# Overlapping the last residual adds, the final RMSNorm and the output stores with the end of the layer-1 PEER phase

A Trainium2 kernel in raw Bass, reviewed for correctness before it was run.

## The reference

~~~python
import math
import jax, jax.numpy as jnp
from jax import lax
import numpy as np
D_MODEL = 1024
BATCH = 1
SEQ = 512
DEPTH = 2
N_MIXERS = 2
N_CONV = (DEPTH + 1) // 2
N_ATTN = DEPTH // 2
CONV_WIDTH = 31
N_HEADS = 16
HEAD_DIM = D_MODEL // N_HEADS
BLOCK_Q = 128
PEER_HEADS = 8
PEER_DQ = 256
PEER_DQH = PEER_DQ // 2
N_KEYS = 128
N_EXPERTS = N_KEYS * N_KEYS
PEER_TOPK = 16
PEER_CHUNK = 128
ADA_CHUNKS = 6
EPS = 1e-6
kernel_name = 'hybrid_conv_stickbreak_peer_adaln'
def _rmsnorm(x, g):
    x32 = x.astype(jnp.float32)
    y = x32 * lax.rsqrt(jnp.mean(x32 * x32, axis=-1, keepdims=True) + EPS)
    return y.astype(x.dtype) * g
def _layernorm(x, g, b):
    x32 = x.astype(jnp.float32)
    mu = jnp.mean(x32, axis=-1, keepdims=True)
    var = jnp.mean(jnp.square(x32 - mu), axis=-1, keepdims=True)
    y = (x32 - mu) * lax.rsqrt(var + EPS)
    return y.astype(x.dtype) * g + b
def _conformer_conv(h, w_in, b_in, w_dw, b_dw, ln_g, ln_b, w_out, b_out):
    a, gate = jnp.split(h @ w_in + b_in, 2, axis=-1)
    u = a * jax.nn.sigmoid(gate)
    u = lax.conv_general_dilated(
        u, w_dw[:, None, :], window_strides=(1,),
        padding=[(CONV_WIDTH - 1, 0)],
        dimension_numbers=('NWC', 'WIO', 'NWC'),
        feature_group_count=D_MODEL) + b_dw
    u = jax.nn.silu(_layernorm(u, ln_g, ln_b))
    return u @ w_out + b_out
def _stick_breaking_attention(h, w_qkv, w_o):
    B, S, _ = h.shape
    qkv = (h @ w_qkv).reshape(B, S, 3, N_HEADS, HEAD_DIM)
    q = jnp.transpose(qkv[:, :, 0], (0, 2, 1, 3))
    k = jnp.transpose(qkv[:, :, 1], (0, 2, 1, 3))
    v = jnp.transpose(qkv[:, :, 2], (0, 2, 1, 3))
    scale = 1.0 / math.sqrt(HEAD_DIM)
    outs = []
    for blk in range(S // BLOCK_Q):
        q0 = blk * BLOCK_Q
        kend = q0 + BLOCK_Q
        qb = q[:, :, q0:kend]
        kb = k[:, :, :kend]
        vb = v[:, :, :kend]
        z = jnp.einsum('bhqd,bhkd->bhqk', qb, kb).astype(jnp.float32) * scale
        t_idx = q0 + jnp.arange(BLOCK_Q)[:, None]
        s_idx = jnp.arange(kend)[None, :]
        mask = s_idx < t_idx
        log_beta = jax.nn.log_sigmoid(z)
        log_1m = jnp.where(mask, -jax.nn.softplus(z), 0.0)
        log_w = log_beta + lax.cumsum(log_1m, axis=3, reverse=True) - log_1m
        a = jnp.where(mask, jnp.exp(log_w), 0.0).astype(vb.dtype)
        outs.append(jnp.einsum('bhqk,bhkd->bhqd', a, vb))
    o = jnp.concatenate(outs, axis=2)
    o = jnp.transpose(o, (0, 2, 1, 3)).reshape(B, S, N_HEADS * HEAD_DIM)
    return o @ w_o
def _peer(h, w_q, sub_keys, u_tab, v_tab):
    B, S, D = h.shape
    T = B * S
    hf = h.reshape(T, D)
    q = (hf @ w_q).reshape(T, PEER_HEADS, 2, PEER_DQH)
    s = jnp.einsum('thcd,hcnd->thcn', q, sub_keys).astype(jnp.float32)
    top_s, top_i = lax.top_k(s, PEER_TOPK)
    cand = (top_s[:, :, 0, :, None] + top_s[:, :, 1, None, :]).reshape(
        T, PEER_HEADS, PEER_TOPK * PEER_TOPK)
    best_s, best_c = lax.top_k(cand, PEER_TOPK)
    i1 = jnp.take_along_axis(top_i[:, :, 0], best_c // PEER_TOPK, axis=-1)
    i2 = jnp.take_along_axis(top_i[:, :, 1], best_c % PEER_TOPK, axis=-1)
    experts = i1 * N_KEYS + i2
    gates = jax.nn.softmax(best_s, axis=-1).astype(h.dtype)
    n_chunk = T // PEER_CHUNK
    hk = PEER_HEADS * PEER_TOPK
    xs = hf.reshape(n_chunk, PEER_CHUNK, D)
    es = experts.reshape(n_chunk, PEER_CHUNK, hk)
    gs = gates.reshape(n_chunk, PEER_CHUNK, hk)
    def chunk(args):
        xc, ec, gc = args
        u_sel = u_tab[ec]
        act = jax.nn.gelu(jnp.einsum('tkd,td->tk', u_sel, xc), approximate=False) * gc
        return jnp.einsum('tk,tkd->td', act, v_tab[ec])
    y = lax.map(chunk, (xs, es, gs))
    return y.reshape(B, S, D)
def setup_inputs(seed: int = 0) -> dict:
    key = jax.random.key(seed)
    ks = jax.random.split(key, 24)
    D = D_MODEL
    n = jax.random.normal
    f = jnp.float32
    inv = D ** -0.5
    return {
        'x': n(ks[0], (BATCH, SEQ, D), f),
        'c': n(ks[1], (BATCH, D), f),
        'ada_w': n(ks[2], (DEPTH, D, ADA_CHUNKS * D), f) * (0.5 * inv),
        'ada_b': n(ks[3], (DEPTH, ADA_CHUNKS * D), f) * 0.01,
        'norm_mix_g': 1.0 + 0.02 * n(ks[4], (DEPTH, D), f),
        'norm_ffn_g': 1.0 + 0.02 * n(ks[5], (DEPTH, D), f),
        'cv_w_in': n(ks[6], (N_CONV, D, 2 * D), f) * inv,
        'cv_b_in': n(ks[7], (N_CONV, 2 * D), f) * 0.01,
        'cv_w_dw': n(ks[8], (N_CONV, CONV_WIDTH, D), f) * CONV_WIDTH ** -0.5,
        'cv_b_dw': n(ks[9], (N_CONV, D), f) * 0.01,
        'cv_ln_g': 1.0 + 0.02 * n(ks[10], (N_CONV, D), f),
        'cv_ln_b': n(ks[11], (N_CONV, D), f) * 0.01,
        'cv_w_out': n(ks[12], (N_CONV, D, D), f) * inv,
        'cv_b_out': n(ks[13], (N_CONV, D), f) * 0.01,
        'sb_w_qkv': n(ks[14], (N_ATTN, D, 3 * N_HEADS * HEAD_DIM), f) * inv,
        'sb_w_o': n(ks[15], (N_ATTN, N_HEADS * HEAD_DIM, D), f) * (N_HEADS * HEAD_DIM) ** -0.5,
        'pk_w_q': n(ks[16], (DEPTH, D, PEER_HEADS * PEER_DQ), f) * inv,
        'pk_keys': n(ks[17], (DEPTH, PEER_HEADS, 2, N_KEYS, PEER_DQH), f) * PEER_DQH ** -0.5,
        'pk_u': n(ks[18], (DEPTH, N_EXPERTS, D), f) * inv,
        'pk_v': n(ks[19], (DEPTH, N_EXPERTS, D), f),
        'final_g': 1.0 + 0.02 * n(ks[20], (D,), f),
    }
def reference(x, c, ada_w, ada_b, norm_mix_g, norm_ffn_g, cv_w_in, cv_b_in, cv_w_dw,
              cv_b_dw, cv_ln_g, cv_ln_b, cv_w_out, cv_b_out, sb_w_qkv, sb_w_o,
              pk_w_q, pk_keys, pk_u, pk_v, final_g):
    c_act = jax.nn.silu(c)
    for i in range(DEPTH):
        mod = (c_act @ ada_w[i] + ada_b[i])[:, None, :]
        sh1, sc1, g1, sh2, sc2, g2 = jnp.split(mod, ADA_CHUNKS, axis=-1)
        h = _rmsnorm(x, norm_mix_g[i]) * (1.0 + sc1) + sh1
        j = i // N_MIXERS
        if i % N_MIXERS == 0:
            m = _conformer_conv(h, cv_w_in[j], cv_b_in[j], cv_w_dw[j], cv_b_dw[j],
                                cv_ln_g[j], cv_ln_b[j], cv_w_out[j], cv_b_out[j])
        else:
            m = _stick_breaking_attention(h, sb_w_qkv[j], sb_w_o[j])
        x = x + g1 * m
        h = _rmsnorm(x, norm_ffn_g[i]) * (1.0 + sc2) + sh2
        x = x + g2 * _peer(h, pk_w_q[i], pk_keys[i], pk_u[i], pk_v[i])
    return _rmsnorm(x, final_g)
_drawn_inputs = setup_inputs
def setup_inputs(seed=0):
    import zlib
    import numpy as np
    out = dict(_drawn_inputs(seed))
    spreads = {}
    factors = {'norm_mix_g': 2.736,
     'cv_b_in': 4.221,
     'cv_b_dw': 3.205,
     'cv_ln_g': 2.922,
     'cv_ln_b': 4.126,
     'cv_b_out': 3.014,
     'final_g': 2.939}
    for name, (base, spread) in spreads.items():
        noise = np.random.default_rng([zlib.crc32(name.encode()), seed]).standard_normal(out[name].shape)
        drawn = base * np.exp(spread * noise) if base else spread * noise
        out[name] = __import__('jax').numpy.asarray(drawn.astype(out[name].dtype))
    for name, factor in factors.items():
        out[name] = (out[name] * factor).astype(out[name].dtype)
    return out
~~~

## The kernel before

This version passed the check below.

Parts that the change does not touch are left out, as marked.

~~~python
from contextlib import ExitStack, contextmanager
import concourse.bass as bass
from concourse import mybir
F32 = mybir.dt.float32
I32 = mybir.dt.int32
U32 = mybir.dt.uint32
ALU = mybir.AluOpType
ACT = mybir.ActivationFunctionType
AX = mybir.AxisListType
P = 128
D = 1024
SEQ = 512
DEPTH = 2
KB = D // P
TILES = SEQ // P
HALF = 2 * P
WIDTH = 31
HEADS = 16
HD = D // HEADS
PAIRS = HEADS // 2
PH = 8
NK = 128
TOPK = 16
PICKS = PH * TOPK
MANY, FEW = 4, 4
CAND = MANY * TOPK + (TOPK - MANY) * FEW
assert (MANY + 1) * (FEW + 1) > TOPK
EPS = 1e-6
LOWEST = -3.0e38
NC = 256
CHUNK = KB * NC
UR = 8
VR = 4
BATCH = 8
BATCHES = PICKS // BATCH
ROUNDS = 2
ROUND = NK // ROUNDS
GROUP = 8
GROUPS = HALF // GROUP
SPARE = 2
QUAD = 4
PER_BATCH = NK // (2 * BATCHES)
COLS = {}
# ... lines 44 to 48 left out
N_COLS = _at
ADA_CHUNKS = 6 * D // NC
STRIP = 32
STRIPS = P // STRIP
NOW = 8
QKV = [kind * 4 + j for j in range(4) for kind in range(3)]
AHEAD = (4, 8)
AMID = (5, 9)
REST = [_i for _i in QKV if _i not in AHEAD + AMID]
FIRST = 6
CHAIN = ([("glu", 0, h, i) for h in range(2) for i in range(8)] +
# ... lines 60 to 65 left out
NUMBER = {_c: _n for _n, _c in enumerate(CHAIN)}
LATE, SPARES = 6, 6
BESIDE = ({("glu", 0, 0, _i): [(0, _n) for _n in range(NOW + max(2 * _i - 2, 0), NOW + max(2 * _i, 1))] for _i in range(1, 8)} |
# ... lines 69 to 71 left out
AHEAD_AT = NUMBER["qkv", 1, 1, AHEAD[0]]
ADA = [_a for _c in CHAIN for _a in BESIDE.get(_c, ())]
OF_ADA = {_a: _n for _n, _a in enumerate(ADA)}
# ... lines 75 to 105 left out
def build(nc, a, out):
    with ExitStack() as ctx:
        def sb(name, shape, dt=F32):
            return ctx.enter_context(nc.sbuf_tensor(name, shape, dt))
        def ps(name):
            return ctx.enter_context(nc.psum_tensor(name, [P, 512], F32))
        def sem(name):
            return ctx.enter_context(nc.semaphore(name))
# ... lines 114 to 176 left out
        columns_of = [h_t, h_w]
        keys_t = region[:, 0:4096].rearrange("p (k t) -> p k t", k=KB)
        values = region[:, 4096:8192].rearrange("p (t n) -> p t n", t=TILES)
        q_t = region[:, 8192:10240].rearrange("p (k t) -> p k t", k=KB)
        room = [[region[:, 10240 + i * 2048:10240 + (i + 1) * 2048] for i in range(3)],
                [r.rearrange("p r n -> p (r n)") for r in (u_rows[:, 2:4, :], v_rows[:, 0:2, :], u_rows[:, 4:6, :])]]
        beta_of, stay_of = ([r[i].rearrange("p (e t n) -> p e t n", e=2, t=2) for r in room] for i in (0, 2))
        a_t_of = [r[1].rearrange("p (e j q) -> p e j q", e=2, q=HALF) for r in room]
        PAST = WIDTH - 1
        LONG = PAST + SEQ
        u_t = region[:, 0:KB * LONG].rearrange("p (k t) -> p k t", k=KB)
        c_ts = [region[:, 4336 + i * 2048:6384 + i * 2048].rearrange("p (k t) -> p k t", k=KB) for i in range(2)]
        ln_rstd = region[:, 8432:8688]
        b_out_row = region[0:1, 8704:9728]
        c_sq = region[:, 12800:14848].rearrange("p (k t) -> p k t", k=KB)
        final_row = region[:, 0:1024]
        rank_room = [region[:, 10240:12288], u_rows[:, 2:4, :].rearrange("p r n -> p (r n)")]
        chosen_of = [r[:, 1024:].rearrange("p (k n) -> p k n", k=TOPK) for r in rank_room]
        gates_0 = region[:, SPARE * HALF:].rearrange("p (i t) -> p i t", t=HALF)
        gates_1 = region[:, 0:ROUND * HALF].rearrange("p (q i r) -> p q i r", i=ROUND, r=QUAD)
        out_e = [ps(f"out_e{i}") for i in range(4)]
        acc = [ps("acc0"), ps("acc1")]
        mid = [ps("mid0"), ps("mid1")]
        turned = [acc[0], acc[1], mid[1]]
        UNITS = 2 * HEADS
        AFTER = FIRST
        PROJECTED = ((0, 1), (2,), (3, 4), (5,), (6, 7), (8,), (), ())
        def keys_seen(tt):
# ... lines 205 to 237 left out
        v_in = [sem(f"v_in{i}") for i in range(VR)]
        u_used, v_used = sem("u_used"), sem("v_used")
        dots_ready, gelu_ready, acts_ready, x_dense, x_gather = map(
            sem, ("dots_ready", "gelu_ready", "acts_ready", "x_dense", "x_gather"))
        utab_in = [sem(f"utab_in{i}") for i in range(2)]
        vtab_in = [sem(f"vtab_in{i}") for i in range(2)]
        picks_t_full, picks_t_ready, hots_ready, hots_marked, hots_weighed, gates_full, gates_ready = map(
            sem, ("picks_t_full", "picks_t_ready", "hots_ready", "hots_marked", "hots_weighed", "gates_full", "gates_ready"))
        e_dots_full, e_gelu_ready, e_act_ready, vtab_used = map(
            sem, ("e_dots_full", "e_gelu_ready", "e_act_ready", "vtab_used"))
        act_steps, dve_steps, pool_steps = sem("act_steps"), sem("dve_steps"), sem("pool_steps")
        pool_waits_met, dve_waits_met = sem("pool_waits_met"), sem("dve_waits_met")
        last_root_ready, out_ready, stored = sem("last_root_ready"), sem("out_ready"), sem("stored")
        LAST = (2, 3, 0, 1)
        CREDIT = 2
        U_CREDIT, V_CREDIT = BATCH, BATCH
        def full(stage, l, h, i):
            return NUMBER[stage, l, h, i] + 1
        def free(stage, l, h, i):
            return CREDIT + NUMBER[stage, l, h, i] + 1
        def half_no(l, h):
            return 2 * l + h
        def norm_no(l, h, which, tt):
            return ((l * 2 + which) * 2 + (1 - h if l and not which else h)) * 2 + tt
        def normed_rows(h, which, tt):
            return h_rows[:, tt, :] if which and h else xn
        N_NORMS = 4 * 2 * DEPTH
        PK = {(l, h): half_no(l, h) * 8 for l in range(DEPTH) for h in range(2)}
        quarters = [slice(0, KB // 2), slice(KB // 2, KB)]
        block = ctx.enter_context(nc.Block())
        def dense_no(l, g, i=0):
            return (l * ROUNDS + g) * ROUND + i
        @block.sync
        def _(sp):
# ... lines 272 to 274 left out
            def load(n):
                stage, l, h, i = CHAIN[n]
                if (stage, l, h) == ("qkv", 1, 1) and i in AHEAD:
                    sp.wait_ge(vtab_used, l * NK - 1 + n % 2)
                elif n >= 2:
                    sp.wait_ge(acc_full, n - 1)
# ... lines 281 to 283 left out
            def load_ada(l, i):
                n = OF_ADA[l, i]
                sp.wait_ge(*((ada_used, n - 1) if n >= 2 else (now_used, NOW)))
                sp.dma_start(ada_slots[n % 2], src["ada", l][i, :, :]).then_inc(ada_in[n % 2], 16)
            def load_late():
# ... lines 289 to 294 left out
            def tables(l):
# ... lines 296 to 300 left out
                for s in range(2):
                    if l == 0:
                        sp.wait_ge(late_used, LATE - 1 + s)
                    else:
                        sp.wait_ge(acc_full, len(CHAIN) - 1 + (len(CHAIN) + s) % 2)
                    u_in_(s, s)
                    v_in_(s, s)
                sp.wait_ge(e_dots_full, dense_no(l, 0) + 1)
                u_in_(2, 0)
                def pair(i, more):
                    for s in range(2):
                        n = i * 2 + s + dense_no(l, 0)
                        if s == 0 or more:
                            sp.wait_ge(e_dots_full, n)
                            u_in_(i * 2 + (s + 1), 1 - s)
                        sp.wait_ge(vtab_used, n - 1)
                        v_in_(i * 2 + s, s)
                with sp.Fori(1, NK // 2 - 1) as i:
                    pair(i, True)
                pair(NK // 2 - 1, False)
            def load_x(h):
                sp.dma_start(x[:, 2 * h:2 * h + 2, :], a["x"][h * HALF:(h + 1) * HALF, :].rearrange("(t p) d -> p t d", p=P)
                             ).then_inc(x_in[h], 16)
            for i in range(NOW):
                sp.dma_start(now[i], a["ada0"][i, :, :]).then_inc(now_in[i], 16)
                if i == 1:
                    sp.dma_start(ada_bias[:, :], a["ada_b"][0, :].rearrange("(i n) -> i n", n=NC)).then_inc(bias_in, 16)
                if i == 3:
                    load_x(0)
            for n in range(len(CHAIN)):
                load(n)
# ... lines 332 to 339 left out
                if at == ("glu", 0, 1, 4):
                    sp.wait_ge(ada_full, 2)
                    sp.dma_start(ada_bias[:, :], a["ada_b"][1, :].rearrange("(i n) -> i n", n=NC)).then_inc(bias_in, 16)
                if at[:3] == ("pk", 0, 1) and at[3] < SPARES:
                    sp.dma_start(spare_slots[at[3]], a["ada1"][ADA_CHUNKS - LATE - SPARES + at[3], :, :]).then_inc(spare_in[at[3]], 16)
                if n + 1 == AHEAD_AT:
                    load_late()
                    tables(0)
                if at == ("qkv", 1, 0, QKV[5]):
                    sp.wait_ge(u_used, 2 * PICKS + U_CREDIT)
                    sp.dma_start(sub_keys, a["keys1"]).then_inc(keys_in, 16)
            tables(1)
            sp.wait_ge(e_act_ready, DEPTH * NK)
            sp.dma_start(final_row, a["final_g"].partition_broadcast(P)).then_inc(final_in, 16)
            for n, t in enumerate(LAST):
                sp.wait_ge(out_ready, n + 1)
                sp.dma_start(out[t * P:(t + 1) * P, :], x[:, t, :]).then_inc(stored, 16)
            sp.wait_ge(stored, 16 * TILES)
        @block.gpsimd
        def _(pool):
            steps = Steps(pool, pool_steps, pool_waits_met)
            steps(nc.gpsimd.memset(ident[:, :], 0.0))
            steps(nc.gpsimd.affine_select(out=ident[:, :], in_=ident[:, :], compare_op=ALU.not_equal, fill=1.0,
                                          base=0, pattern=[[-1, P]], channel_multiplier=1))
            steps(nc.gpsimd.memset(keep_past[:, :], 1.0))
            steps(nc.gpsimd.affine_select(out=keep_past[:, :], in_=keep_past[:, :], compare_op=ALU.is_gt, fill=0.0,
                                          base=0, pattern=[[-1, P]], channel_multiplier=1))
            steps(nc.gpsimd.memset(not_past[:, :], 0.0))
            steps(nc.gpsimd.affine_select(out=not_past[:, :], in_=not_past[:, :], compare_op=ALU.is_gt, fill=1.0,
                                          base=0, pattern=[[-1, P]], channel_multiplier=1))
            steps(nc.gpsimd.iota(iota16[:, :], pattern=[[1, TOPK]], base=0, channel_multiplier=0,
                                 allow_small_or_imprecise_dtypes=True))
            steps(nc.gpsimd.memset(ones_mean[:, :], 1.0 / D))
            steps(nc.gpsimd.iota(iota_keys[:, :], pattern=[[1, NK]], base=0, channel_multiplier=0,
                                 allow_small_or_imprecise_dtypes=True))
            nc.gpsimd.memset(eps_col[:, :], EPS).then_inc(consts_ready, 1)
            pool.sem_inc(u_used, U_CREDIT)
            pool.sem_inc(v_used, V_CREDIT)
            def stage_indices(q, b, par, dst):
                steps(nc.gpsimd.tensor_copy(idx_now[:, dst, par, :], pick_idx[:, q % 2, bass.ds(b * BATCH, BATCH)]))
            def u_row(q, b, par, r):
                pool.wait_ge(u_used, (b + q * BATCHES) * BATCH + (r + 1 + U_CREDIT - UR))
                steps.apart()
                nc.gpsimd.indirect_dma_start(u_rows[:, r, :], None, a["pk_u"], bass.IndirectOffsetOnAxis(
                    ap=idx_now[:, 0, par, r:r + 1], axis=0)).then_inc(u_in[r], 16)
            def v_row(q, b, par, r):
                pool.wait_ge(v_used, (b + q * BATCHES) * BATCH + (r + 1 + V_CREDIT - VR))
                steps.apart()
                nc.gpsimd.indirect_dma_start(v_rows[:, r % VR, :], None, a["pk_v"], bass.IndirectOffsetOnAxis(
                    ap=idx_now[:, 1, par, r:r + 1], axis=0)).then_inc(v_in[r % VR], 16)
            def indices(q, b, par, dst):
                pool.wait_ge(*((u_used, (b + q * BATCHES) * BATCH + (1 + U_CREDIT - BATCH)) if dst == 0 else
                               (v_used, (b + q * BATCHES) * BATCH + (1 + V_CREDIT - BATCH))))
                steps.apart()
# ... lines 394 to 402 left out
            def look_up(l, h, head):
# ... lines 404 to 406 left out
                here = slice(head * TOPK, (head + 1) * TOPK)
                pool.wait_ge(found, number + 1)
                steps(copy(top_f[:, :, :, :], top_i[:, number % 3]))
                for tc in range(4):
# ... lines 411 to 423 left out
                last.then_inc(looked_up, 1)
                pool.wait_ge(looked_up, number + 1)
            def mask_past(pair):
                for e in range(2):
                    for tt in range(2):
                        pool.wait_ge(sigs_ready, UNITS + 4 * pair + 2 * e + tt + 1)
                        n = keys_seen(tt)
                        for rows, fill in ((stay_of, 1.0), (beta_of, 0.0)):
# ... lines 432 to 435 left out
            for q in range(2 * DEPTH):
                if q % 2 == 0:
                    l = q // 2
                    for h in range(2):
                        for head in range(PH):
                            if (l, h, head) == (1, 0, AFTER):
                                for pair in range(PAIRS):
                                    mask_past(pair)
                            look_up(l, h, head)
                    pool.wait_ge(scores_full, PK[l, 1] + 8)
                    indices(q, 0, 0, 0) if q else stage_indices(q, 0, 0, 0)
                    for r in range(BATCH):
                        u_row(q, 0, 0, r)
                with steps.loop(BATCHES // 2 - 1, 4) as i:
                    for par in range(2):
                        both(q, i * 2 + par, par, (q, i * 2 + (par + 1)))
                both(q, BATCHES - 2, 0, (q, BATCHES - 1))
                both(q, BATCHES - 1, 1, (q + 1, 0) if q % 2 == 0 else None)
        @block.tensor
        def _(pe):
            pe.sem_inc(acc_free, CREDIT)
            pe.sem_inc(scores_ready, CREDIT)
            pe.sem_inc(gates_ready, CREDIT)
            pe.sem_inc(gates_full, CREDIT)
            pe.wait_ge(consts_ready, 1)
            def chunk_in(stage, l, h, i):
                n, m = NUMBER[stage, l, h, i], NUMBER[stage, l, h, i]
                pe.wait_ge(weights_in[n % 2], 16 * (n // 2 + 1))
                pe.wait_ge(acc_free, m + 1)
                return weights[:, n % 2, :], acc[m % 2]
            def by_token(stage, l, h, i, lhs, bias=None):
                w, to = chunk_in(stage, l, h, i)
                for tt in range(2):
                    if bias is not None:
                        nc.tensor.matmul(to[:, tt * NC:(tt + 1) * NC], ones_row[0:1, :], bias[0:1, i * NC:(i + 1) * NC],
                                         start=True, stop=False)
# ... lines 472 to 513 left out
            def beside(stage, l, h, i):
                for layer, n in BESIDE.get((stage, l, h, i), ()):
                    at = OF_ADA[layer, n]
                    pe.wait_ge(ada_in[at % 2], 16 * (at // 2 + 1))
                    ada_chunk(n, ada_slots[at % 2], out_e[1 - layer], n == (0 if layer else NOW)).then_inc(ada_used, 1)
            def ada_bias_in(part, to):
                pe.wait_ge(bias_in, 32 if part == 2 else 16)
                nc.tensor.matmul(to[:, 0:NC], ident[0:ADA_CHUNKS, :], ada_bias[:, :], start=False, stop=True
                                 ).then_inc(ada_full, 1)
            def spread_columns(part, to):
# ... lines 524 to 528 left out
                last.then_inc(cols_full, 1)
            def spread_rows(l, halves, banks):
                if l and halves[0] == 0:
                    pe.wait_ge(x_dense, 2 * l)
# ... lines 533 to 603 left out
            def first_attention():
# ... lines 605 to 626 left out
                def pair_out(pair):
# ... lines 628 to 638 left out
                    last.then_inc(o_full, 1)
                pe.wait_ge(rows_ready, 4 * DEPTH)
                logits(0)
                project(0, 0, 2)
# ... lines 643 to 699 left out
            def peer(l):
# ... lines 701 to 734 left out
                def u_block(pair, s):
                    pe.wait_ge(utab_in[s], pair * 16 + (dense_no(l, 0) // 2 + 1) * 16)
                    n = pair * 2 + (dense_no(l, 0) + s)
                    if type(n) is not int or n >= 2:
                        pe.wait_ge(e_gelu_ready, n - 1)
                    for k in range(KB):
                        last = nc.tensor.matmul(acc[s][:, 0:HALF], weights[:, s, k * P:(k + 1) * P], h_t[:, k, :],
                                                start=k == 0, stop=k == KB - 1)
                    last.then_inc(e_dots_full, 1)
                def v_block(pair, s, stop=False):
                    pe.wait_ge(vtab_in[s], pair * 16 + (dense_no(l, 0) // 2 + 1) * 16)
                    pe.wait_ge(e_act_ready, pair * 2 + (dense_no(l, 0) + s + 1))
                    for tt in range(2):
                        for c in range(2):
                            last = nc.tensor.matmul(out_e[2 * tt + c][:, :], e_act[:, s, tt * P:(tt + 1) * P],
                                                    weights[:, s, D + c * 512:D + (c + 1) * 512], start=False, stop=stop)
                    last.then_inc(vtab_used, 1)
                u_block(0, 0)
                with pe.Fori(0, GROUPS // 2) as i:
                    for s in range(2):
                        first_gates(i, s)
                pe.wait_ge(gates_ready, (l * ROUNDS + 1) * GROUPS + CREDIT)
                clear(3)
                with pe.Fori(0, ROUND // 4) as i:
                    for n in range(2):
                        u_block(i * 2 + n, 1)
                        gates_group(i + GROUPS // 2, n)
                        v_block(i * 2 + n, 0)
                        u_block(i * 2 + (n + 1), 0)
                        v_block(i * 2 + n, 1)
                with pe.Fori((ROUNDS - 1) * ROUND // 2, NK // 2 - 1) as pair:
                    for s in range(2):
                        u_block(pair + s, 1 - s)
# ... lines 768 to 849 left out
        def _(act):
# ... lines 851 to 854 left out
            def roots(h, t, ready=lambda tt: None):
                for tt in range(2):
                    ready(tt)
                    steps(nc.scalar.activation(xn[:, :], x[:, t + tt, :], ACT.Square, accum_out=sumsq[:, h, tt:tt + 1]))
                nc.scalar.activation(root[:, h, :], sumsq[:, h, :], ACT.Sqrt, scale=1.0 / D, bias=eps_col[:, :]).then_inc(root_ready, 1)
            def scaled(h, which, tt):
                nc.scalar.activation(normed_rows(h, which, tt), x[:, 2 * h + tt, :], ACT.Copy, scale=rstd[:, h, tt:tt + 1]).then_inc(xn_ready, 1)
            def squares(l, h, which):
                if which:
                    act.wait_ge(acc_free, free("out", l, h, 3))
# ... lines 865 to 868 left out
                elif h:
                    act.wait_ge(x_gather, l)
                roots(h, 2 * h, (lambda tt: act.wait_ge(x_dense, 2 * l - 1 + tt)) if l and not (which or h) else lambda tt: None)
            def norm(l, h, which, between=None, query=None, scores_of=None):
                act.wait_ge(mod_ready, 3 if l else 1 + which)
                act.wait_ge(rstd_ready, norm_no(l, h, which, 0) // 2 + 1)
                for tt in range(2):
# ... lines 876 to 887 left out
            def take_quarter(h, which, tt, g, bank):
# ... lines 889 to 893 left out
                return last
            def spread_rows(l, halves, banks):
                rows = [g1_row, g2_row]
                for i in halves:
# ... lines 898 to 900 left out
            def glu(h, i):
# ... lines 902 to 904 left out
                nc.scalar.activation(u_t[:, i, PAST + h * HALF:PAST + (h + 1) * HALF], acc[m % 2][:, 0:HALF], ACT.Identity,
                                     bias=col("b_in", i)).then_inc(acc_free, 1)
            def square_dev(h):
                for n, blocks in enumerate(quarters):
                    act.wait_ge(centred, 2 * h + n + 1)
                    nc.scalar.activation(c_sq[:, blocks, :], c_ts[h][:, blocks, :], ACT.Square).then_inc(squared, 1)
            def deviation(h):
                act.wait_ge(var_full, h + 1)
                nc.scalar.activation(ln_rstd, var, ACT.Sqrt, bias=eps_col[:, :]).then_inc(dev_ready, 1)
            def silu(h):
                for n, blocks in enumerate(quarters):
# ... lines 916 to 920 left out
            def take(h, j, kind):
# ... lines 922 to 925 left out
                to = (q_t[:, 2 * j:2 * j + 2, :], keys_t[:, 2 * j:2 * j + 2, h * HALF:(h + 1) * HALF],
                      values[:, 2 * h:2 * h + 2, j * NC:(j + 1) * NC])[kind]
                nc.scalar.activation(to, two, ACT.Copy).then_inc(acc_free, 1)
            def first_attention():
                def sigmoids(pair):
# ... lines 931 to 946 left out
                def pair_out(pair):
                    act.wait_ge(o_full, pair + 1)
                    nc.scalar.activation(q_t[:, pair, :], mid[pair % 2][:, 0:HALF], ACT.Copy).then_inc(o_ready, 1)
                sigmoids(0)
                take(0, 0, 2)
# ... lines 952 to 960 left out
            def second_attention():
# ... lines 962 to 978 left out
                def pair_out(pair):
                    act.wait_ge(o_full, PAIRS + pair + 1)
                    nc.scalar.activation(q_t[:, pair, :], mid[0][:, 0:HALF], ACT.Copy).then_inc(o_ready, 1)
                act.wait_ge(looked_up, PK[1, 0] + FIRST)
                sigmoids(0)
# ... lines 984 to 990 left out
            def take_q(l, h, i):
                act.wait_ge(acc_full, full("pk", l, h, i))
                nc.scalar.activation(qs[:, i % 2, :], acc[NUMBER["pk", l, h, i] % 2][:, :], ACT.Copy).then_inc(acc_free, 1)
            def take_scores(l, h, i, bank=None):
                act.wait_ge(scores_full, PK[l, h] + i + 1)
# ... lines 996 to 1023 left out
            def peer(l):
                act.wait_ge(picks_t_full, l + 1)
                nc.scalar.activation(pick_t[:, 0:2, :].rearrange("p m t -> p (m t)"), mid[0][:, :], ACT.Copy)
                nc.scalar.activation(pick_t[:, 2, :], mid[1][:, 0:HALF], ACT.Copy).then_inc(picks_t_ready, 1)
                exps(l, 1)
                def take_gates(g, i, s):
# ... lines 1030 to 1036 left out
                    else:
                        act.wait_ge(e_act_ready, i * 4 + (dense_no(l, 0) + 2 * s + 1))
                        nc.scalar.activation(gates_1[:, bass.ds(i * (2 * SPARE) + s * SPARE, SPARE), :, :],
                                             mid[s][:, :].rearrange("p (q r i) -> p q i r", q=SPARE, r=QUAD), ACT.Copy
# ... lines 1041 to 1056 left out
                row_gelu(2 * l, 0)
                for g in range(ROUNDS):
                    q = 2 * l + g
                    def blocks(b):
                        for n in range(PER_BATCH):
                            act.wait_ge(e_dots_full, b * PER_BATCH + (dense_no(l, g) + n + 1))
                            nc.scalar.activation(e_act[:, n % 2, :], acc[n % 2][:, 0:HALF], ACT.Gelu).then_inc(e_gelu_ready, 1)
                            if g == 0 and n % 2:
                                take_gates(1, b, n // 2)
                    with act.Fori(0, BATCHES - 1) as b:
                        blocks(b)
                        row_gelu(q, b + 1)
                    blocks(BATCHES - 1)
                    if g == 0:
                        row_gelu(q + 1, 0)
            def ada(part):
                act.wait_ge(ada_full, part + 1)
                nc.scalar.activation(ada_rows[:, :], out_e[part % 2][:, 0:NC], ACT.Copy).then_inc(ada_ready, 1)
            squares(0, 0, 0)
            act.wait_ge(rstd_ready, 1)
            scaled(0, 0, 0)
            act.wait_ge(xn_t_full, 2)
            scaled(0, 0, 1)
            squares(0, 1, 0)
            ada(0)
            act.wait_ge(mod_ready, 1)
            for g in range(2):
                last = take_quarter(0, 0, 0, g, first_turned[0][g])
            last.then_inc(h_t_ready, 1)
            for i in range(4):
                glu(0, i)
            norm(0, 1, 0)
            for i in range(4, 8):
                glu(0, i)
            for i in range(8):
                if i == 5:
                    square_dev(0)
                if i == 7:
                    silu(0)
                glu(1, i)
                if i == 1:
                    ada(1)
# ... lines 1099 to 1122 left out
            first_attention()
            squares(1, 0, 1)
            norm(1, 0, 1, lambda: (take(1, 1, 1), take(1, 1, 2)))
            select(1, 0, range(FIRST))
            for i in REST:
                take(1, i % 4, i // 4)
            second_attention()
            take_q(1, 0, FIRST)
            take_scores(1, 0, FIRST)
            squares(1, 1, 1)
            norm(1, 1, 1, None, (1, 0, PH - 1), (1, 0, PH - 1, out_e[0]))
            select(1, 1, between={2: lambda: take_back(1, 0), 3: lambda: exps(1, 0), 4: lambda: take_back(1, 1)})
            peer(1)
            for t in LAST:
                act.wait_ge(*((x_gather, DEPTH) if t >= 2 else (x_dense, 2 * DEPTH - 1 + t)))
                steps(nc.scalar.activation(xn[:, :], x[:, t, :], ACT.Square, accum_out=sumsq[:, t // 2, t % 2:t % 2 + 1]))
                nc.scalar.activation(root[:, t // 2, t % 2:t % 2 + 1], sumsq[:, t // 2, t % 2:t % 2 + 1], ACT.Sqrt, scale=1.0 / D,
                                     bias=eps_col[:, :]).then_inc(last_root_ready, 1)
        @block.vector
        def _(dve):
            steps = Steps(dve, dve_steps, dve_waits_met)
            tt_op, ts_op = nc.vector.tensor_tensor, nc.vector.tensor_scalar
            stt_op = nc.vector.scalar_tensor_tensor
            dve.wait_ge(consts_ready, 1)
            dve.wait_ge(cols_in, 16)
            def reciprocal_root(l, h, which):
                dve.wait_ge(root_ready, norm_no(l, h, which, 0) // 2 + 1)
                nc.vector.reciprocal(rstd[:, h, :], root[:, h, :]).then_inc(rstd_ready, 1)
            def spread_columns(part):
                dve.wait_ge(cols_full, part + 1)
# ... lines 1153 to 1161 left out
            def residual(l, h, i):
# ... lines 1163 to 1169 left out
                to = x[:, 2 * h:2 * h + 2, at]
                tt_op(to, to, both, ALU.add).then_inc(acc_free, 1)
                dve.wait_ge(acc_free, free("out", l, h, i))
            def conv(h, i, taps):
# ... lines 1174 to 1202 left out
            def attention(h):
                def head_weights(head, par, e):
# ... lines 1205 to 1218 left out
                    for tt, n in enumerate(keys):
                        if tt:
                            steps.settle()
                        tt_op(beta[:, e, tt, 0:n - 1], beta[:, e, tt, 0:n - 1], stay[:, e, tt, 1:n], ALU.mult).then_inc(a_ready, 1)
                with steps.loop(PAIRS // 2, 8 if h else 24) as i:
                    for par in range(2):
# ... lines 1225 to 1317 left out
            def u_dot(q, b, r):
                dve.wait_ge(u_in[r], (b + q * BATCHES) * 16 + 16)
                stt_op(out=u_rows[:, r, :], in0=u_rows[:, r, :], scalar=1.0, in1=h_rows[:, q % 2, :], op0=ALU.mult, op1=ALU.mult,
                       accum_out=dots[:, bass.ds(b * BATCH + r, 1)]).then_inc(u_used, 1)
            def dots_done(q, b):
                dve.wait_ge(u_used, (b + q * BATCHES) * BATCH + (BATCH + U_CREDIT))
                dve.sem_inc(dots_ready, 1)
            def weigh(q, b):
                dve.wait_ge(gelu_ready, b + (q * BATCHES + 1))
                at = bass.ds(b * BATCH, BATCH)
                tt_op(acts[:, at], acts[:, at], pick_gate[:, 1, q % 2, at], ALU.mult).then_inc(acts_ready, 1)
                dve.wait_ge(acts_ready, b + (q * BATCHES + 1))
            def v_add(q, b, r):
# ... lines 1331 to 1333 left out
                stt_op(out=y[:, :], in0=v_rows[:, r % VR, :], scalar=acts[:, bass.ds(b * BATCH + r, 1)], in1=y[:, :],
                       op0=ALU.mult, op1=ALU.add).then_inc(v_used, 1)
            def add_gather(g, c):
                half = slice(c * 512, (c + 1) * 512)
                steps(tt_op(y_tmp[:, :], y[:, half], g2_row[:, half], ALU.mult))
                steps(tt_op(x[:, 2 + g, half], x[:, 2 + g, half], y_tmp[:, :], ALU.add))
            def peer(l):
# ... lines 1341 to 1352 left out
                def first_hots(i, s):
# ... lines 1354 to 1362 left out
                    mine = hot1[:, s, 0:GROUP // 2, :]
                    tt_op(mine, mine, pick_t[:, 2, own].unsqueeze(2).to_broadcast(half), ALU.mult).then_inc(hots_ready, 1)
                dve.wait_ge(h_rows_ready, 2 * l + 2)
                pairs = GROUPS // 2 // BATCH
# ... lines 1367 to 1374 left out
                for g in range(ROUNDS):
# ... lines 1376 to 1378 left out
                    def four(b, after):
                        weigh(q, b)
                        for n in range(PER_BATCH):
# ... lines 1382 to 1387 left out
                            dve.wait_ge(e_gelu_ready, b * PER_BATCH + (dense_no(l, g) + n + 1))
                            tt_op(e_now, e_now, gate, ALU.mult).then_inc(e_act_ready, 1)
                            if g == 0 and n % 2 == 0:
                                hots(b, n // 2)
                            for r in range(n * BATCH // PER_BATCH, (n + 1) * BATCH // PER_BATCH):
                                if after:
                                    u_dot(*after, r)
                                v_add(q, b, r)
                        if after:
                            dots_done(*after)
                    with steps.loop(BATCHES - 1, PER_BATCH if g == 0 else 0) as b:
                        four(b, (q, b + 1))
                    four(BATCHES - 1, (q + 1, 0) if g == 0 else None)
                    dve.wait_ge(v_used, (q + 1) * PICKS + V_CREDIT)
                    dve.wait_ge(gates_full, (l + 1) * ROUNDS * GROUPS + CREDIT)
                    for c in range(2):
                        add_gather(g, c)
                dve.sem_inc(x_gather, 1)
            def add_dense(l, tt):
                dve.wait_ge(vtab_used, (l + 1) * NK)
                for c in range(2):
                    steps.behind(tt_op(y_tmps[:, c, :], out_e[2 * tt + c][:, :], g2_row[:, c * 512:(c + 1) * 512], ALU.mult))
                for c in range(2):
                    half = slice(c * 512, (c + 1) * 512)
                    steps.behind(tt_op(x[:, tt, half], x[:, tt, half], y_tmps[:, c, :], ALU.add))
                steps.settle()
                dve.sem_inc(x_dense, 1)
            dve.wait_ge(c_silu_ready, 1)
            steps(nc.vector.memset(c_pad[:, :, :], 0.0))
            nc.vector.tensor_copy(c_pad[:, :, STRIP - 1:STRIP], c_act[:, :].unsqueeze(2)).then_inc(c_pad_ready, 1)
            nc.vector.tensor_reduce(strips[:, :], ident[:, :].rearrange("p (j m) -> p m j", j=STRIPS), axis=AX.X, op=ALU.add
                                    ).then_inc(strips_ready, 1)
            reciprocal_root(0, 0, 0)
            steps(nc.vector.memset(u_t[:, :, 0:PAST], 0.0))
            spread_columns(0)
            dve.wait_ge(mod_ready, 1)
# ... lines 1424 to 1484 left out
            residual(1, 1, 0)
            rank(1, 0, FIRST, lambda: residual(1, 1, 1), True)
            residual(1, 1, 2)
            residual(1, 1, 3)
            reciprocal_root(1, 1, 1)
            rank(1, 0, PH - 1)
            less_best(1, 0)
            for head in range(PH):
                rank(1, 1, head)
                if head == 5:
                    softmax(1, 0)
            less_best(1, 1)
            peer(1)
            add_dense(1, 0)
            add_dense(1, 1)
            dve.wait_ge(final_in, 16)
            for n, t in enumerate(LAST):
                dve.wait_ge(last_root_ready, n + 1)
                steps(nc.vector.reciprocal(rstd[:, t // 2, t % 2:t % 2 + 1], root[:, t // 2, t % 2:t % 2 + 1]))
                stt_op(out=x[:, t, :], in0=x[:, t, :], scalar=rstd[:, t // 2, t % 2:t % 2 + 1], in1=final_row, op0=ALU.mult,
                       op1=ALU.mult).then_inc(out_ready, 1)
def kernel(**inputs):
    import numpy as np
    import concourse.bacc as bacc
    from concourse.bass_utils import run_bass_kernel_spmd
    a = {k: np.asarray(v) for k, v in inputs.items()}
    def chunked(w):
        n = w.shape[1]
        return np.ascontiguousarray(w.reshape(KB, P, n // NC, NC).transpose(2, 1, 0, 3)).reshape(n // NC, P, CHUNK)
    def column(v):
        return v.reshape(-1, P).T
    w_in = a["cv_w_in"][0].reshape(D, 2, KB, P).transpose(0, 2, 1, 3).reshape(D, 2 * D)
    arrays = {
# ... lines 1518 to 1533 left out
    for name, array in arrays.items():
        array = np.ascontiguousarray(array)
        feeds[f"in_{name}"] = array
        aps[name] = nc.dram_tensor(f"in_{name}", array.shape, mybir.dt.from_np(array.dtype), kind="ExternalInput").ap()
    out = nc.dram_tensor("out", (SEQ, D), F32, kind="ExternalOutput").ap()
# ... lines 1539 to 1542 left out
~~~

## The change

The change shortens the kernel's tail. The final gain row is loaded during the last table stream into a row buffer that the gather has finished with. Tile 2 is normalised while the last expert blocks still run, with ScalarE scaling it and GpSimd applying the gain. The dense residual add starts on tile 0 as soon as its two banks are complete, and half of tile 1's add moves to ScalarE and GpSimd. Near the start, ScalarE squares the second half of x only after it has produced the first transposed block.

~~~diff
--- before.py
+++ after.py
@@ -188,9 +188,9 @@
         c_ts = [region[:, 4336 + i * 2048:6384 + i * 2048].rearrange("p (k t) -> p k t", k=KB) for i in range(2)]
         ln_rstd = region[:, 8432:8688]
         b_out_row = region[0:1, 8704:9728]
         c_sq = region[:, 12800:14848].rearrange("p (k t) -> p k t", k=KB)
-        final_row = region[:, 0:1024]
+        final_row, first_scaled = h_rows[:, 0, :], u_rows[:, 0, :]
         rank_room = [region[:, 10240:12288], u_rows[:, 2:4, :].rearrange("p r n -> p (r n)")]
         chosen_of = [r[:, 1024:].rearrange("p (k n) -> p k n", k=TOPK) for r in rank_room]
         gates_0 = region[:, SPARE * HALF:].rearrange("p (i t) -> p i t", t=HALF)
         gates_1 = region[:, 0:ROUND * HALF].rearrange("p (q i r) -> p q i r", i=ROUND, r=QUAD)
@@ -247,8 +247,10 @@
             sem, ("e_dots_full", "e_gelu_ready", "e_act_ready", "vtab_used"))
         act_steps, dve_steps, pool_steps = sem("act_steps"), sem("dve_steps"), sem("pool_steps")
         pool_waits_met, dve_waits_met = sem("pool_waits_met"), sem("dve_waits_met")
         last_root_ready, out_ready, stored = sem("last_root_ready"), sem("out_ready"), sem("stored")
+        x_first, rstd_first, scaled_first, out_first, v_half, x_shared, y_copied = map(
+            sem, ("x_first", "rstd_first", "scaled_first", "out_first", "v_half", "x_shared", "y_copied"))
         LAST = (2, 3, 0, 1)
         CREDIT = 2
         U_CREDIT, V_CREDIT = BATCH, BATCH
         def full(stage, l, h, i):
@@ -314,10 +316,18 @@
                             sp.wait_ge(e_dots_full, n)
                             u_in_(i * 2 + (s + 1), 1 - s)
                         sp.wait_ge(vtab_used, n - 1)
                         v_in_(i * 2 + s, s)
-                with sp.Fori(1, NK // 2 - 1) as i:
-                    pair(i, True)
+                if l < DEPTH - 1:
+                    with sp.Fori(1, NK // 2 - 1) as i:
+                        pair(i, True)
+                else:
+                    with sp.Fori(1, NK // 2 - NK // 8) as i:
+                        pair(i, True)
+                    sp.wait_ge(u_used, (2 * l + 1) * PICKS + U_CREDIT)
+                    sp.dma_start(final_row, a["final_g"].partition_broadcast(P)).then_inc(final_in, 16)
+                    with sp.Fori(NK // 2 - NK // 8, NK // 2 - 1) as i:
+                        pair(i, True)
                 pair(NK // 2 - 1, False)
             def load_x(h):
                 sp.dma_start(x[:, 2 * h:2 * h + 2, :], a["x"][h * HALF:(h + 1) * HALF, :].rearrange("(t p) d -> p t d", p=P)
                              ).then_inc(x_in[h], 16)
@@ -348,12 +358,13 @@
                 if at == ("qkv", 1, 0, QKV[5]):
                     sp.wait_ge(u_used, 2 * PICKS + U_CREDIT)
                     sp.dma_start(sub_keys, a["keys1"]).then_inc(keys_in, 16)
             tables(1)
-            sp.wait_ge(e_act_ready, DEPTH * NK)
-            sp.dma_start(final_row, a["final_g"].partition_broadcast(P)).then_inc(final_in, 16)
             for n, t in enumerate(LAST):
-                sp.wait_ge(out_ready, n + 1)
+                if n:
+                    sp.wait_ge(out_ready, n)
+                else:
+                    sp.wait_ge(out_first, 1)
                 sp.dma_start(out[t * P:(t + 1) * P, :], x[:, t, :]).then_inc(stored, 16)
             sp.wait_ge(stored, 16 * TILES)
         @block.gpsimd
         def _(pool):
@@ -450,8 +461,15 @@
                     for par in range(2):
                         both(q, i * 2 + par, par, (q, i * 2 + (par + 1)))
                 both(q, BATCHES - 2, 0, (q, BATCHES - 1))
                 both(q, BATCHES - 1, 1, (q + 1, 0) if q % 2 == 0 else None)
+            pool.wait_ge(final_in, 16)
+            pool.wait_ge(scaled_first, 1)
+            nc.gpsimd.tensor_tensor(x[:, LAST[0], :], first_scaled, final_row, ALU.mult).then_inc(out_first, 1)
+            pool.wait_ge(y_copied, 1)
+            half = slice(512, D)
+            steps(nc.gpsimd.tensor_tensor(qs[:, 0, :], qs[:, 0, :], g2_row[:, half], ALU.mult))
+            nc.gpsimd.tensor_tensor(x[:, 1, half], x[:, 1, half], qs[:, 0, :], ALU.add).then_inc(x_shared, 1)
         @block.tensor
         def _(pe):
             pe.sem_inc(acc_free, CREDIT)
             pe.sem_inc(scores_ready, CREDIT)
@@ -747,8 +765,10 @@
                     for tt in range(2):
                         for c in range(2):
                             last = nc.tensor.matmul(out_e[2 * tt + c][:, :], e_act[:, s, tt * P:(tt + 1) * P],
                                                     weights[:, s, D + c * 512:D + (c + 1) * 512], start=False, stop=stop)
+                        if stop and not tt:
+                            last.then_inc(v_half, 1)
                     last.then_inc(vtab_used, 1)
                 u_block(0, 0)
                 with pe.Fori(0, GROUPS // 2) as i:
                     for s in range(2):
@@ -1065,25 +1085,33 @@
                                 take_gates(1, b, n // 2)
                     with act.Fori(0, BATCHES - 1) as b:
                         blocks(b)
                         row_gelu(q, b + 1)
+                    if l == DEPTH - 1 and g:
+                        act.wait_ge(x_first, 1)
+                        square_last(LAST[0])
                     blocks(BATCHES - 1)
                     if g == 0:
                         row_gelu(q + 1, 0)
+            def square_last(t):
+                steps(nc.scalar.activation(xn[:, :], x[:, t, :], ACT.Square, accum_out=sumsq[:, t // 2, t % 2:t % 2 + 1]))
+            def root_last(t):
+                nc.scalar.activation(root[:, t // 2, t % 2:t % 2 + 1], sumsq[:, t // 2, t % 2:t % 2 + 1], ACT.Sqrt, scale=1.0 / D,
+                                     bias=eps_col[:, :]).then_inc(last_root_ready, 1)
             def ada(part):
                 act.wait_ge(ada_full, part + 1)
                 nc.scalar.activation(ada_rows[:, :], out_e[part % 2][:, 0:NC], ACT.Copy).then_inc(ada_ready, 1)
             squares(0, 0, 0)
             act.wait_ge(rstd_ready, 1)
             scaled(0, 0, 0)
             act.wait_ge(xn_t_full, 2)
             scaled(0, 0, 1)
-            squares(0, 1, 0)
             ada(0)
             act.wait_ge(mod_ready, 1)
             for g in range(2):
                 last = take_quarter(0, 0, 0, g, first_turned[0][g])
             last.then_inc(h_t_ready, 1)
+            squares(0, 1, 0)
             for i in range(4):
                 glu(0, i)
             norm(0, 1, 0)
             for i in range(4, 8):
@@ -1132,13 +1160,20 @@
             squares(1, 1, 1)
             norm(1, 1, 1, None, (1, 0, PH - 1), (1, 0, PH - 1, out_e[0]))
             select(1, 1, between={2: lambda: take_back(1, 0), 3: lambda: exps(1, 0), 4: lambda: take_back(1, 1)})
             peer(1)
-            for t in LAST:
+            root_last(LAST[0])
+            act.wait_ge(u_used, 2 * DEPTH * PICKS + U_CREDIT)
+            act.wait_ge(rstd_first, 1)
+            nc.scalar.activation(first_scaled, x[:, LAST[0], :], ACT.Copy, scale=rstd[:, 1, 0:1]).then_inc(scaled_first, 1)
+            act.wait_ge(vtab_used, DEPTH * NK)
+            nc.scalar.activation(qs[:, 0, :], out_e[3][:, :], ACT.Copy).then_inc(y_copied, 1)
+            for t in LAST[1:]:
                 act.wait_ge(*((x_gather, DEPTH) if t >= 2 else (x_dense, 2 * DEPTH - 1 + t)))
-                steps(nc.scalar.activation(xn[:, :], x[:, t, :], ACT.Square, accum_out=sumsq[:, t // 2, t % 2:t % 2 + 1]))
-                nc.scalar.activation(root[:, t // 2, t % 2:t % 2 + 1], sumsq[:, t // 2, t % 2:t % 2 + 1], ACT.Sqrt, scale=1.0 / D,
-                                     bias=eps_col[:, :]).then_inc(last_root_ready, 1)
+                if t == 1:
+                    act.wait_ge(x_shared, 1)
+                square_last(t)
+                root_last(t)
         @block.vector
         def _(dve):
             steps = Steps(dve, dve_steps, dve_waits_met)
             tt_op, ts_op = nc.vector.tensor_tensor, nc.vector.tensor_scalar
@@ -1399,16 +1434,31 @@
                         four(b, (q, b + 1))
                     four(BATCHES - 1, (q + 1, 0) if g == 0 else None)
                     dve.wait_ge(v_used, (q + 1) * PICKS + V_CREDIT)
                     dve.wait_ge(gates_full, (l + 1) * ROUNDS * GROUPS + CREDIT)
+                    if l == DEPTH - 1 and g:
+                        first_root()
                     for c in range(2):
                         add_gather(g, c)
+                    if l == DEPTH - 1 and not g:
+                        dve.sem_inc(x_first, 1)
                 dve.sem_inc(x_gather, 1)
-            def add_dense(l, tt):
-                dve.wait_ge(vtab_used, (l + 1) * NK)
-                for c in range(2):
+            def first_root():
+                dve.wait_ge(last_root_ready, 1)
+                nc.vector.reciprocal(rstd[:, 1, 0:1], root[:, 1, 0:1]).then_inc(rstd_first, 1)
+            def scale_last(n, t):
+                dve.wait_ge(last_root_ready, n + 1)
+                steps(nc.vector.reciprocal(rstd[:, t // 2, t % 2:t % 2 + 1], root[:, t // 2, t % 2:t % 2 + 1]))
+                stt_op(out=x[:, t, :], in0=x[:, t, :], scalar=rstd[:, t // 2, t % 2:t % 2 + 1], in1=final_row, op0=ALU.mult,
+                       op1=ALU.mult).then_inc(out_ready, 1)
+            def add_dense(l, tt, halves=range(2)):
+                if tt:
+                    dve.wait_ge(vtab_used, (l + 1) * NK)
+                else:
+                    dve.wait_ge(v_half, l + 1)
+                for c in halves:
                     steps.behind(tt_op(y_tmps[:, c, :], out_e[2 * tt + c][:, :], g2_row[:, c * 512:(c + 1) * 512], ALU.mult))
-                for c in range(2):
+                for c in halves:
                     half = slice(c * 512, (c + 1) * 512)
                     steps.behind(tt_op(x[:, tt, half], x[:, tt, half], y_tmps[:, c, :], ALU.add))
                 steps.settle()
                 dve.sem_inc(x_dense, 1)
@@ -1495,15 +1545,12 @@
                     softmax(1, 0)
             less_best(1, 1)
             peer(1)
             add_dense(1, 0)
-            add_dense(1, 1)
+            add_dense(1, 1, range(1))
             dve.wait_ge(final_in, 16)
-            for n, t in enumerate(LAST):
-                dve.wait_ge(last_root_ready, n + 1)
-                steps(nc.vector.reciprocal(rstd[:, t // 2, t % 2:t % 2 + 1], root[:, t // 2, t % 2:t % 2 + 1]))
-                stt_op(out=x[:, t, :], in0=x[:, t, :], scalar=rstd[:, t // 2, t % 2:t % 2 + 1], in1=final_row, op0=ALU.mult,
-                       op1=ALU.mult).then_inc(out_ready, 1)
+            for n, t in enumerate(LAST[1:]):
+                scale_last(n + 1, t)
 def kernel(**inputs):
     import numpy as np
     import concourse.bacc as bacc
     from concourse.bass_utils import run_bass_kernel_spmd
~~~

## The check

The check is the build for the chip, then a run in the instruction-level simulator with its race detector on. The run must end, and the outputs must be finite and agree with the reference within bounds. The ways it can end:

A. it passes
B. a data race: two accesses to the same memory (SBUF, PSUM or DRAM) that nothing orders, a PSUM bank conflict among them
C. a semaphore race: a wait that different increments can meet, or an increment or clear that is not ordered with a wait and can change what the wait sees
D. deadlock or hang: instructions wait on each other for ever, whether the build finds the cycle, the simulator stops, or the run times out
E. NaN or inf turns up in an output or on the way
F. wrong values: finite, but they differ from the reference by more than the check allows
G. a read of memory that was never written or still holds another tile's data, or an access out of bounds
H. the build refuses the kernel: no space, an operand or instruction that the hardware rules do not allow, or a check of the builder such as low-precision accumulation
I. the chip stops the program with an error

## The review, before the run

**Same-engine order in `add_dense` (highest risk).** The routine issues its operations with `steps.behind`, not `steps`, and calls `steps.settle()` only at the end.

- Before, the order was multiply c=0, multiply c=1, add c=0, add c=1, with two buffers `y_tmps[:, c, :]`. Each add had one other operation between it and the multiply that feeds it.
- `Steps` is not shown. `add_gather` has one `y_tmp` and uses plain `steps`, so plain `steps` must wait for its own instruction. Two buffers plus `behind` make sense only if `behind` lets the next operation issue while the latest one is in flight. `if tt: steps.settle()` in `attention` fits: after `behind`, only the newest step may be unfinished.
- `add_dense(1, 1, range(1))` now issues `y_tmps[:, 0, :] = out_e[2] * g2_row[:, 0:512]`. The very next step is `x[:, 1, 0:512] += y_tmps[:, 0, :]`.
- If k steps came before, the multiply is step k+1. The wait after it covers k, and the add reads `y_tmps[:, 0, :]` with nothing covering k+1. The settle comes after the read.
- The Trainium skill's VectorE page says program order on the Vector engine does not make such a read-after-write safe without a semaphore or an intervening operation. Shortening the loop removed the intervening operation.
- This is harmless only if `behind` waits for all earlier steps before issuing. In that case the original two-buffer arrangement would have gained nothing.

**`final_row` in `h_rows[:, 0, :]`.** Its last reader is `u_dot` for q=2. SP waits for `(2*1+1)*128 + 8 = 392`, which is exactly all dots up to q=2; q=3 reads `h_rows[:, 1, :]`. The wait sits after pair 47, near block 95. Those dots end around block 60, so SP cannot block there. The loops 1..47 and 48..62 plus pair 63 cover the old range.

**`first_scaled` in `u_rows[:, 0, :]`.** ACT waits for `u_used` at 4*128+8 = 520, which is every dot. Safe.

**Tile 2.** The order is `x_first`, square, root, `rstd_first`, scaled copy, `scaled_first`, GpSimd multiply, `out_first`, store. Each link has its own semaphore. `x_first` follows settled steps. `square_last` is outside `act.Fori`, so its step count stays static.

**Tile 1, upper half.** ACT waits for `vtab_used` at 256 and copies `out_e[3]`, while DVE reads only `out_e[2]`, a different bank. GpSimd's multiply goes through `steps` before its add reads `qs`. ACT waits for `x_dense` 4 and `x_shared` 1 before squaring. The two halves of `x[:, 1, :]` are disjoint.

**`v_half`.** It is raised after the matmul into `out_e[1]`, so DVE reads banks 0 and 1 while PE writes 2 and 3. This needs `stop` to be true for one block per layer; the call is out of sight, but only the final block should close the group.

**Counts.**
- `last_root_ready` reaches 4, and the waits are 1, 2, 3, 4.
- `out_ready` reaches 3, and the waits are 1, 2, 3.
- `x_dense` still reaches 4, and `stored` reaches 64.

**Deadlock.** `first_root` waits for ACT after its last gelu. ACT needs nothing from DVE that comes later than `four(15)`. No cycle found.

**Moved `squares(0, 1, 0)`.** DVE raises `mod_ready` from `spread_columns(0)`, before it can need the second root. The wait that protects `xn` only moves later. Safe.

**Hidden aliases.** `xn` is now written during the q=3 gather, and `qs` during the dense tail. If either shares bytes with `y` or `y_tmps`, that is also a race. Their allocations are not shown.

**Numerics.** The arithmetic is the same, with multiplies on other engines in fp32.

The least trusted place is the one-half call of `add_dense`, where the add directly follows the multiply that feeds it.

A 0.24, B 0.63, C 0.02, D 0.03, E 0.01, F 0.03, G 0.02, H 0.01, I 0.01

Forecast: B

## The result

The version failed with a data race.

~~~text
RaceCondition: Single-core race (core 0)
READ(scratch) without proper synchronization with prior op WRITE(scratch) which is DVE instruction #3788, but this READ is only synchronized with DVE instructions through #3787.
Prior Instruction I-15627 : DVE TensorTensor wait:S[vtab_used]>=256 out=[dt.float32@scratch_set+2048:[[3072, 128], [1, 512]]] in=[dt.float32@out_e2_set:[[512, 128], [1, 512]], dt.float32@g2_row_set:[[1024, 128], [1, 512]]] op=AluOpType.mult  update:S[dve_steps]++1
Current Instruction I-15629 : DVE TensorTensor wait:S[dve_steps]>=2060 out=[dt.float32@x_set+1024:[[4096, 128], [1, 512]]] in=[dt.float32@x_set+1024:[[4096, 128], [1, 512]], dt.float32@scratch_set+2048:[[3072, 128], [1, 512]]] op=AluOpType.add  update:S[dve_steps]++1
~~~

## The repair

A later version passed the same check. Against the failing version:

~~~diff
--- before.py
+++ after.py
@@ -1451,18 +1451,20 @@
                 stt_op(out=x[:, t, :], in0=x[:, t, :], scalar=rstd[:, t // 2, t % 2:t % 2 + 1], in1=final_row, op0=ALU.mult,
                        op1=ALU.mult).then_inc(out_ready, 1)
             def add_dense(l, tt, halves=range(2)):
                 if tt:
                     dve.wait_ge(vtab_used, (l + 1) * NK)
                 else:
                     dve.wait_ge(v_half, l + 1)
                 for c in halves:
                     steps.behind(tt_op(y_tmps[:, c, :], out_e[2 * tt + c][:, :], g2_row[:, c * 512:(c + 1) * 512], ALU.mult))
+                if len(halves) == 1:
+                    steps.settle()
                 for c in halves:
                     half = slice(c * 512, (c + 1) * 512)
                     steps.behind(tt_op(x[:, tt, half], x[:, tt, half], y_tmps[:, c, :], ALU.add))
                 steps.settle()
                 dve.sem_inc(x_dense, 1)
             dve.wait_ge(c_silu_ready, 1)
             steps(nc.vector.memset(c_pad[:, :, :], 0.0))
             nc.vector.tensor_copy(c_pad[:, :, STRIP - 1:STRIP], c_act[:, :].unsqueeze(2)).then_inc(c_pad_ready, 1)
             nc.vector.tensor_reduce(strips[:, :], ident[:, :].rearrange("p (j m) -> p m j", j=STRIPS), axis=AX.X, op=ALU.add
~~~

## Why

**The fault.** The change lets `add_dense` run on a subset of halves and calls it for tile 1 as `add_dense(1, 1, range(1))`. Both loops then make a single trip, so two operations become direct neighbours on VectorE:

- the multiply, `tt_op(y_tmps[:, c, :], out_e[2 * tt + c][:, :], g2_row[...], ALU.mult)`, which writes `y_tmps[:, 0, :]`;
- the add, `tt_op(x[:, tt, half], x[:, tt, half], y_tmps[:, c, :], ALU.add)`, which reads it.

Both are issued with `steps.behind`. The only `steps.settle()` in the routine comes after the add.

**Matching the message to the code.** The prior instruction multiplies `out_e2_set` by `g2_row_set` after `S[vtab_used]>=256`. That is `out_e[2 * 1 + 0]`, with `(l + 1) * NK` = 2 * 128 = 256. The current instruction reads and writes `x_set+1024` over 512 columns. Tile 1 starts at element 1024 of each 4096-element row, so this is `x[:, 1, 0:512]`. Both name `scratch_set+2048`, the buffer behind `y_tmps[:, 0, :]`.

**The count.** The add waits for `dve_steps>=2060`. The detector says it is ordered with VectorE instructions through #3787, while the multiply is #3788. So 2060 is the count before the multiply, and the multiply's own increment makes it 2061. The add needed 2061. `add_dense(1, 0)` ends with `steps.settle()` and no VectorE step lies between, so the wait for 2060 appears to be already met when the multiply starts.

**Why the older form passed.** With two halves the order is multiply 0, multiply 1, add 0, add 1. A wait that lags by one step covers multiply 0 at add 0, and multiply 1 at add 1. The second half supplied the distance that `behind` relies on, and `range(1)` removed it. `add_dense(1, 0)` still has that distance, and the report does not name it.

**The repair.** `if len(halves) == 1:` with `steps.settle()` stands between the multiply loop and the add loop. In the one-half call VectorE now waits for the multiply's own increment before it issues the add. This cures the fault: it is a real wait on the producing instruction, not a change to what the detector looks at. The two-half calls keep their overlap. The diff holds nothing else, so no line of it is unrelated.

The later version differs by these two lines and passes the whole check. The other parts of the change therefore stood as they were: the `h_rows` and `u_rows` reuse, the GpSimd share of tile 1, `v_half`, and the moved `squares(0, 1, 0)`.

**Not settled.** The body of `Steps` is left out. That `behind` leaves the newest step uncovered, and that `settle` covers that newest step, follows from the message and from the repair passing. No run shows a wrong output value from this race.

## On a chip

It could do harm: the Trainium skill's page "VectorE: DVE Perf Modes" reports stale data measured on trn2 when a Vector operation reads what the one just before it wrote, with no semaphore between them. The measured cases are a [P,1] operand and the tail of a tile. Here the add reads all 512 fp32 columns from the start, in the order they are written, so whether stale columns would actually appear is not shown (not run on a chip).

## The review in hindsight

The review named the fault and its letter. The deciding step was to write out the operation order of `add_dense` for two halves and then for `range(1)`, and to see that the shorter loop put the add directly behind the multiply that feeds it.

The body of `Steps` was not in view, and the review worked out what `behind` must mean from its uses. `add_gather` has one buffer and uses plain `steps`. `add_dense` has two buffers and uses `behind`. `attention` calls `steps.settle()` before a later multiply of its loop. From these it concluded that "The wait after it covers k, and the add reads `y_tmps[:, 0, :]` with nothing covering k+1". The tool's numbers have that shape: ordered through #3787, with the producer at #3788.

It also said what would have made the place harmless, namely a `behind` that waits for every earlier step, and it kept a chance of 0.24 for passing. Its other closed suspicions are consistent with the repaired version passing. No real flaw stands out.

## What to carry to other kernels

When a loop that spaces a producer from its consumer is shortened, count the operations left between the two and compare that with how far the wait lags. A wait that lags by one step can cover the writer only while at least one other counted step stands between writer and reader, so with a trip count of one the reader needs a wait that covers the writer itself. Program order on VectorE is no substitute. If a helper's body is not in view, compare its call sites: which ones use two buffers, which use one, and where a full settle is added.
